# A change to a kernel

A Trainium2 kernel in raw Bass. Each change is traced through the code before it is run; then its result is given, and at the end why.

## The inputs

From the reference program:

~~~python
D_MODEL = 1024
BATCH = 1
SEQ = 256
DEPTH = 2
MLA_HEADS = 8
MLA_NOPE = 64
MLA_ROPE = 32
MLA_V = 64
MLA_Q_RANK = 768
MLA_KV_RANK = 256
DSA_HEADS = 4
DSA_DIM = 64
IDX_HEADS = 8
IDX_DIM = 32
DSA_TOPK_MAX = 256
RET_HEADS = 4
RET_DK = 64
RET_DV = 64
RET_CHUNK = 128
D_FF = 4 * D_MODEL
ROPE_THETA = 10000.0
EPS = 1e-6
Q_BLOCK = 128
MIX_WIDTH = MLA_HEADS * MLA_V + DSA_HEADS * DSA_DIM + RET_HEADS * RET_DV
MLA_COLS = (MLA_Q_RANK, MLA_KV_RANK, MLA_ROPE)
DSA_COLS = (DSA_HEADS * DSA_DIM, DSA_DIM, DSA_DIM, IDX_HEADS * IDX_DIM, IDX_DIM, IDX_HEADS)
RET_COLS = (RET_HEADS * RET_DK, RET_HEADS * RET_DK, RET_HEADS * RET_DV, RET_HEADS * RET_DV)
SPLITS = MLA_COLS + DSA_COLS + RET_COLS
IN_WIDTH = sum(SPLITS)
DEPTH_2 = 1
ATT_PATTERNS = ((128, 1), (512, 4), (2048, 16))
N_ATT_GROUPS = 3
HEADS_PER_GROUP = 4
ATT_HEADS = N_ATT_GROUPS * HEADS_PER_GROUP
HEAD_DIM = 64
ATT_WIDTH = ATT_HEADS * HEAD_DIM
ATT_OUT_WIDTH = HEADS_PER_GROUP * HEAD_DIM
RWKV_HEADS = 8
def setup_inputs(seed=0):
    out = dict(first_inputs(seed))
    for name, value in second_inputs(seed + 1).items():
        if name != "x":
            out[name + "_2"] = value
    return out
def setup_inputs(seed=0):
    import zlib
    import numpy as np
    out = dict(_drawn_inputs(seed))
    spreads = {}
    factors = {'q_norm_gain_2': 3.31,
     'k_norm_gain_2': 5.541,
     'rwkv_ln_b_2': 4.073,
     'b_group_router_2': 56.13,
     'b_expert_router_2': 3.072}
    for name, (base, spread) in spreads.items():
        noise = np.random.default_rng([zlib.crc32(name.encode()), seed]).standard_normal(out[name].shape)
        drawn = base * np.exp(spread * noise) if base else spread * noise
        out[name] = jnp.asarray(drawn.astype(out[name].dtype))
    for name, factor in factors.items():
        out[name] = (out[name] * factor).astype(out[name].dtype)
    return out
~~~

## The kernel

This version passes the check below. Parts that the changes do not touch are left out, as marked.

~~~python
from contextlib import ExitStack
import numpy as np
import concourse.bass as bass
import concourse.mybir as mybir
from concourse.alu_op_type import AluOpType as ALU
F32 = mybir.dt.float32
F32R = mybir.dt.float32r
ACT = mybir.ActivationFunctionType
AX = mybir.AxisListType
def col_blocks(width):
    return [(c, min(512, width - c)) for c in range(0, width, 512)]
P = 128
SEQ, D = 256, 1024
T = SEQ // P
KD = D // P
# ... lines 16 to 18 left out
MLA_H, NOPE, ROPE, MLA_V = 8, 64, 32, 64
QK = NOPE + ROPE
Q_RANK, KV_RANK = 768, 256
DSA_H, DSA_E = 4, 64
IDX_H, IDX_E = 8, 32
TOPK = min(256, SEQ // 4)
RET_H, RET_E = 4, 64
D_FF = 4 * D
IN_COLUMNS = (("cq", Q_RANK), ("ckv", KV_RANK), ("kr", ROPE), ("aq", DSA_H * DSA_E), ("ak", DSA_E), ("av", DSA_E), ("qi", IDX_H * IDX_E),
# ... lines 28 to 39 left out
RW_H, RW_E = 8, 64
# ... lines 41 to 45 left out
EG, EPG, D_EXP = 4, 8, 512
NE = EG * EPG
# ... lines 48 to 50 left out
LEVELS = [2 ** i for i in range(1, 7)]
G_MIX, G_QKV, G_MLP, G_RET, N_GAIN = 0, 8, 16, 24, 26
SLOT = 4096
# ... lines 54 to 63 left out
        self.full, self.read = full, {"A": read_act, "V": read_dve}
        self.u, last, cnt = {}, {}, {"A": 0, "V": 0}
        for stage, i, bank, eng in plan:
# ... lines 67 to 71 left out
        self.n, self.cnt = len(self.u), cnt
class UnitView:
    def __init__(self, units, eng, psum, turn=None):
        self.U, self.e, self.ps, self.turn = units, eng, psum, turn
# ... lines 76 to 81 left out
    def bank(self, key):
        banks = self.U.u[key][1]
        return self.ps[:, banks[0]:banks[-1] + 1, :].rearrange("p b w -> p (b w)")
    def begin(self, key):
        prev = self.U.u[key][4]
        for eng in "AV":
            self._wait_count(eng, max((c for e, c in prev if e == eng), default=0))
        return self.bank(key)
# ... lines 90 to 93 left out
    def finish(self, key, ins):
        self.issued += 1
        assert self.U.u[key][0] == self.issued, (key, self.issued)
        ins.then_inc(self.U.full, 1)
    def wait_full(self, key):
        if self.U.u[key][0] > self.seen["full"]:
            self.seen["full"] = self.U.u[key][0]
            self.e.wait_ge(self.U.full, self.full_count(key))
        return self.bank(key)
    def emptied_by(self, key, ins, eng):
        n, bank, want, idx, _ = self.U.u[key]
# ... lines 105 to 112 left out
class RoundUnits:
    def __init__(self, full, read_act, read_dve, plan):
        self.full, self.read = full, {"A": read_act, "V": read_dve}
        self.u, cnt, last = {}, {"A": 0, "V": 0}, {}
        for key, bank, eng in plan:
            cnt[eng] += 1
            last[bank] = (eng, cnt[eng])
        self.cnt, self.n = dict(cnt), len(plan)
        seen, cnt = {}, {"A": 0, "V": 0}
        for key, bank, eng in plan:
            cnt[eng] += 1
            before = (*seen[bank], 0) if bank in seen else (*last[bank], 1)
            self.u[key] = (len(self.u) + 1, bank, eng, cnt[eng], before)
            seen[bank] = (eng, cnt[eng])
class RoundView:
    def __init__(self, units, eng, psum, body):
        self.U, self.e, self.ps, self.body = units, eng, psum, body
    def bank(self, key):
        return self.ps[:, self.U.u[key][1], :]
    def full_at(self, key, ago=0):
        return (self.body + (1 - ago)) * self.U.n + self.U.u[key][0]
    def begin(self, key):
        eng, idx, ago = self.U.u[key][4]
        self.e.wait_ge(self.U.read[eng], (self.body + (1 - ago)) * self.U.cnt[eng] + idx)
        return self.bank(key)
    def finish(self, key, ins):
        ins.then_inc(self.U.full, 1)
    def wait_full(self, key, ago=0):
        self.e.wait_ge(self.U.full, self.full_at(key, ago))
        return self.bank(key)
    def emptied_by(self, key, ins):
        ins.then_inc(self.U.read[self.U.u[key][2]], 1)
    def wait_emptied(self, key, ago=0):
        _, _, eng, idx, _ = self.U.u[key]
        self.e.wait_ge(self.U.read[eng], (self.body + (1 - ago)) * self.U.cnt[eng] + idx)
class Signal:
    def __init__(self, sem, per_turn):
        self.sem, self.per_turn = sem, per_turn
    def wait(self, eng, k, turn=None):
# ... lines 152 to 164 left out
        self.per, self.last = per, held
class SplitWeights:
# ... lines 167 to 182 left out
    def wait_loaded(self, eng, j, turn):
        mine = [i for i in range(self.n) if i % self.raws == j % self.raws]
        eng.wait_ge(self.loaded[j % self.raws], turn * (16 * len(mine)) + 16 * (mine.index(j) + 1))
    def wait_hi(self, eng, j, turn):
        eng.wait_ge(self.hi, turn * self.n + j + 1)
    def wait_lo(self, eng, j, turn, ago=0):
        order = self.lo_order[self.pieces[j][1]]
        eng.wait_ge(self.lo[self.pieces[j][1]], (turn + (self.looped - ago)) * len(order) + order.index(j) + 1)
    def wait_raw_free(self, eng, j, turn):
        ago, i = self.held_before(j, self.raws)
        if self.looped or not ago:
            self.wait_lo(eng, i, turn, ago)
    def wait_split_free(self, view, j, turn):
# ... lines 196 to 199 left out
        if unit is None:
            view.e.wait_ge(self.used, (turn + (self.looped - ago)) * len(self.used_order) + self.used_order.index(i) + 1)
        elif ago:
            view.e.wait_ge(self.U.full, turn * self.U.n + self.U.u[unit][0])
# ... lines 204 to 207 left out
GROUPS = [(True, t, (h, h + 2)) for t in range(T) for h in range(2)] + \
# ... lines 209 to 211 left out
IDX_UNITS = [(t, (h, h + 4)) for t in range(T) for h in range(IDX_H // 2)]
RET_UNITS = [(t, s, h) for t, s in ((0, 0), (1, 0), (1, 1)) for h in range(2)]
# ... lines 214 to 319 left out
def in_columns(w):
    ends = np.cumsum([0] + [n for _, n in IN_COLUMNS])
    at = {name: slice(ends[i], ends[i + 1]) for i, (name, _) in enumerate(IN_COLUMNS)}
# ... lines 323 to 338 left out
def piece_offsets(pieces, shape):
    at, out = 0, {}
    for name, _, _ in pieces:
        out[name] = at
        at += shape(name)[0] * shape(name)[1]
    return out, at
# ... lines 345 to 350 left out
EPT = 2
MOE_SLOTS = 3 * EPT
SLOTS_E = 64
PASSES = SEQ // SLOTS_E
# ... lines 355 to 360 stand in the diff
    for h in range(2):
        plan += [(("gate", h), 4, "A"), (("up", h), 5, "V"), (("hT", h), 4, "A"), (("gt", h), 6, "A"),
                 (("y", h, 0), 5, "V"), (("y", h, 1), 7, "V")]
    return plan + [(("gx", i), bank, "V") for i, bank in enumerate(GATHER_BANKS)]
def shape_tables():
# ... lines 366 to 370 left out
    for dim in (ROPE, DSA_E):
# ... lines 372 to 379 left out
    before, mid = (i[:, None] <= i[None, :]), (i < P // 2)[:, None]
# ... lines 381 to 403 left out
    c["places"] = np.tile(np.arange(SLOTS_E), (P, 1))
# ... lines 405 to 417 left out
def offsets(tables, names):
    at, out = 0, {}
# ... lines 420 to 423 left out
def program(nc, io, out):
    tables = shape_tables()
    with ExitStack() as ctx:
        def sb(name, words, rows=P):
            return ctx.enter_context(nc.sbuf_tensor(name, [rows, words], F32))
        def sem(name):
            return ctx.enter_context(nc.semaphore(name))
# ... lines 431 to 442 left out
        gains2 = sb("gains2", 3 * KD)
        stat = sb("stat", 96)
        stat2 = sb("stat2", 224)
        turns_i = ctx.enter_context(nc.sbuf_tensor("turns_i", [P, 2], mybir.dt.int32))
        rows_low = ctx.enter_context(nc.sbuf_tensor("rows_low", [P, T, D], F32R))
        with ExitStack() as first_block:
            def first_sb(name, shape, dtype=F32R):
                return first_block.enter_context(nc.sbuf_tensor(name, [P] + shape, dtype))
            arena1 = first_sb("arena1", [20368], F32)
            dsa_mask = first_sb("dsa_mask", [T, SEQ])
            eye_r = first_sb("eye_rounded", [P])
# ... lines 454 to 459 left out
        with ExitStack() as moe_rounded:
            moe_rounded.enter_context(nc.sbuf_tensor("under_y", [P, 29572], F32))
            y_parts = moe_rounded.enter_context(nc.sbuf_tensor("y_parts", [P, 2, D], F32R))
        with ExitStack() as moe_rounded:
            moe_rounded.enter_context(nc.sbuf_tensor("under_take", [P, 20784], F32))
            takeT = moe_rounded.enter_context(nc.sbuf_tensor("takeT", [P, SEQ], F32R))
        with ExitStack() as moe_rounded:
            moe_rounded.enter_context(nc.sbuf_tensor("under_rows", [P, 15936], F32))
            rows_high = moe_rounded.enter_context(nc.sbuf_tensor("rows_high", [P, T, D], F32R))
            moe_rounded.enter_context(nc.sbuf_tensor("under_pair", [P, 320], F32))
            take_pair = moe_rounded.enter_context(nc.sbuf_tensor("take_pair", [P, T, 2 * EPT, SLOTS_E], F32R))
        arena2 = sb("arena2", 29572)
        with ExitStack() as projections:
            def second_sb(name, shape, dtype=F32R):
                return projections.enter_context(nc.sbuf_tensor(name, [P] + shape, dtype))
# ... lines 475 to 481 left out
        psum = ctx.enter_context(nc.psum_tensor("psum", [P, 8, 512], F32))
# ... lines 483 to 485 left out
        def first(name):
# ... lines 487 to 502 left out
        qTm = area(12176, MLA_H * SEQ).rearrange("p (h s) -> p h s", h=MLA_H)
        kTm = area(14224, MLA_H * SEQ).rearrange("p (h s) -> p h s", h=MLA_H)
        dsaT = area(16272, 3 * SEQ).rearrange("p (c s) -> p c s", c=3)
        retT = area(17040, 4 * SEQ).rearrange("p (c s) -> p c s", c=4)
# ... lines 507 to 575 left out
        xe_pair = area(12352, 2 * KD * P).rearrange("p (j k n) -> p k j n", j=2, k=KD)
# ... lines 577 to 580 left out
        give = [area(18816 + 256 * j, T * P).rearrange("p (t j n) -> p t j n", t=T, j=EPT) for j in range(2)]
        gate_rows = area(19328, SEQ)
        place, gate_tab = (area(19584 + 272 * j, PASSES * NE * T + EPT * T).rearrange("p (e t) -> p e t", t=T) for j in range(2))
# ... lines 584 to 586 left out
        fullest = stat2[:, 192:196]
        turns_f = stat2[:, 196:197]
# ... lines 589 to 604 left out
        LW = SplitWeights(layer_pieces(), LU, raw_loaded, sem("weights_hi"), {"P": sem("weights_lo_pool"), "V": sem("weights_lo_dve")},
# ... lines 606 to 628 left out
        PW = SplitWeights(second_pieces(), SU, raw2_loaded, sem("weights2_hi"), {"P": sem("weights2_lo"), "V": sem("weights2_lo_dve")},
# ... lines 630 to 666 left out
        gate_ready = sem("gate_ready")
        EU = RoundUnits(sem("moe_unit_full"), sem("moe_emptied_act"), sem("moe_emptied_dve"), moe_plan())
        moe_loaded = [sem(f"moe_loaded{s}") for s in range(MOE_SLOTS)]
# ... lines 670 to 676 stand in the diff
        y_zero = sem("y_zero")
        FU = Units(sem("final_unit_full"), sem("final_emptied_act"), sem("final_emptied_dve"), [("acc", 2 * t + c, 2 * t + c, "VA"[t]) for c in range(2) for t in range(T)])
        def second_weight(name):
# ... lines 680 to 684 left out
            return io["w_out_2"][0, :, b * 512:b * 512 + 512].rearrange("(k p) n -> p k n", p=P), KD, 512
# ... lines 686 to 688 left out
        def second_slot(name):
            _, k, w = second_weight(name)
# ... lines 691 to 697 left out
        def piece_words(W, j):
            _, k, w = layer_weight(W.pieces[j][0], 0) if W is LW else second_piece(W.pieces[j][0])
            return k * w
        def split_low(W, eng, j, turn):
            n = piece_words(W, j)
            W.wait_hi(eng, j, turn)
# ... lines 704 to 716 left out
        def _(sp):
            sp.dma_start(shared_c[:], io["shared_c"]).then_inc(shared_loaded, 16)
            for l in range(DEPTH):
                for j, (name, _, _) in enumerate(LW.pieces):
                    LW.wait_raw_free(sp, j, l)
                    src, k, w = layer_weight(name, l)
                    sp.dma_start(LW.raw(j, k * w), src).then_inc(raw_loaded[j % RAWS], 16)
# ... lines 724 to 728 left out
            for j, (name, _, _) in enumerate(PW.pieces):
# ... lines 730 to 732 left out
                src, k, w = second_piece(name)
                sp.dma_start(PW.raw(j, k * w), src).then_inc(raw2_loaded[j % RAWS2], 16)
# ... lines 735 to 761 left out
            for name, _ in SW.blocks:
                s = SW.where[name][0]
                src, k, w = second_weight(name)
                sp.dma_start(slot(s, k * w).rearrange("p (k n) -> p k n", k=k), src).then_inc(slot_loaded[s], 16)
            def matrices(first_expert):
                for i, w in enumerate(("w_expert_gate_2", "w_expert_up_2", "w_expert_down_2")):
                    for j in range(EPT):
                        yield moe_slot[EPT * i + j], io[w][first_expert + j], EPT * i + j
# ... lines 770 to 774 left out
            for load in loads:
                units.wait_full(load[-1])
                if load is loads[0]:
# ... lines 778 to 782 left out
                    sp.wait_ge(xn2_low, 2)
                if load[0] == "R":
                    sp.dma_start(resident[load[1]], kept[load[1]]).then_inc(resident_loaded[load[1]], 16)
# ... lines 786 to 812 stand in the diff
                cols = slice(c * 512, (c + 1) * 512)
                sp.dma_start(out[0].rearrange("(t p) d -> p t d", p=P)[:, :, cols], y_out[:, :, cols]).then_inc(out_stored, 16)
            sp.wait_ge(out_stored, 32)
        def bridge(pe, units, key, n):
            bank = units.begin(key)
            for _ in range(n):
                pe.matmul(bank[:, 0:SEQ], ident, shared("causal")[:, 0:SEQ], start=True, stop=True)
        def transposes(pe, units, stage, src, js=range(4)):
# ... lines 821 to 833 left out
        def token_major(pe, units, key, lhs, w, ks=None):
            n, k = w.shape[2], w.shape[1]
            ks = ks or range(k)
# ... lines 837 to 842 left out
        def _(pe):
            def split_products(W, units, h, weight, turn):
# ... lines 845 to 848 left out
                def arrived(name):
                    j = W.index[name]
                    _, k, w = weight(name)
                    W.wait_lo(pe, j, turn)
                    return [W.part(j, which, k * w).rearrange("p (k n) -> p k n", k=k) for which in range(2)]
                def read(name, ins):
                    if W.pieces[W.index[name]][2] is None:
                        ins.then_inc(W.used, 1)
                def part(stage, name, cols, first_k, first, last, h=h, last_read=True):
                    w = arrived(name)
                    nk = w[0].shape[1]
# ... lines 860 to 870 left out
            pe.sem_inc(LU.full, LU.n)
            pe.sem_inc(LW.used, len(LW.used_order))
# ... lines 873 to 875 left out
            with pe.Fori(0, DEPTH) as l:
                units = UnitView(LU, pe, psum, l)
                product, arrived, read, part = split_products(LW, units, hTp, lambda name: layer_weight(name, l), l)
# ... lines 879 to 887 left out
                def retention_out(t):
                    bank = units.begin(("retO", t))
                    for h in range(RET_H):
                        mine = [i for i, u in enumerate(RET_UNITS) if (u[0], u[2]) == (t, h % 2)]
                        for i in mine:
                            s = RET_UNITS[i][1]
                            ins = pe.matmul(bank[:, h * RET_E:(h + 1) * RET_E], ret_s[i][:, h // 2 * P:(h // 2 + 1) * P],
                                            proj[:, s, C_RV + h * RET_E:C_RV + (h + 1) * RET_E],
                                            start=(i == mine[0]), stop=(i == mine[-1]))
                    units.finish(("retO", t), ins)
                def index_scores(units_of):
                    for i in units_of:
                        t, heads = IDX_UNITS[i]
                        bank, nk = units.begin(("idxS", i)), (t + 1) * P
                        for j, h in enumerate(heads):
                            r = slice(IDX_E * (h % 4), IDX_E * (h % 4 + 1))
# ... lines 904 to 922 stand in the diff
                    for c in range(len(GROUPS[g][2]) * (GROUPS[g][1] + 1)):
                        ins = pe.transpose(bank[:, c * P:(c + 1) * P], scores[g % 2][:, c * P:(c + 1) * P], ident)
                    units.finish(("PT", g), ins)
                def attend_values(g):
                    dsa, t, heads = GROUPS[g]
                    units.wait_emptied(("PT", g))
                    bank = units.begin(("O", g))
                    for j, h in enumerate(heads):
                        for s in range(t + 1):
                            c = j * (t + 1) + s
                            v = proj[:, s, C_AV:C_AV + DSA_E] if dsa else kv[:, s, h, NOPE:NOPE + MLA_V]
# ... lines 934 to 936 left out
                def turn_mix(j):
                    bank = units.begin(("mixT", j))
                    src = (mix_mla, mix_rest)[j // 2]
# ... lines 940 to 996 left out
                for t in range(T):
                    bank = units.begin(("retT", t))
                    for c in range(4):
                        ins = pe.transpose(bank[:, c * P:(c + 1) * P], proj[:, t, C_RQ + c * P:C_RQ + (c + 1) * P], ident)
# ... lines 1001 to 1018 stand in the diff
                retention_out(0)
                project_q(2, 0)
                turn_probs(0)
                turn_probs(1)
# ... lines 1023 to 1030 stand in the diff
                project_kv(1)
                turn_probs(2)
                turn_probs(3)
# ... lines 1034 to 1132 left out
            _, _, _, part2 = split_products(PW, units, hTp2, second_piece, 0)
# ... lines 1134 to 1190 left out
            for i in range(NA + 2):
                if i < NA:
                    t, hg = ATT_UNITS[i]
                    bank, nk = units.begin(("S", i)), (t + 1) * P
# ... lines 1195 to 1225 left out
            def turn_rw(js):
                for j in js:
                    t, src = j // 4, (bufA, bufB, bufK, bufR)[j % 4]
# ... lines 1229 to 1253 left out
            for t in range(T):
# ... lines 1255 to 1263 left out
                last = len(LEVELS) - 1
                for i in range(len(LEVELS)):
# ... lines 1266 to 1279 left out
                    for par in range(2):
                        n, m = 2 * t + par, core[par]
                        units.wait_emptied(("X", 8 * n + i), *([("TT", 8 * n + i)] if i else []))
# ... lines 1283 to 1346 left out
            def project_out2(t, c, ks):
                if ks[0] % 4 == 0:
                    units.wait_emptied(("mixT", 2 * t + ks[0] // 4))
# ... lines 1350 to 1410 left out
            def give_back(halves_, last=False):
                for c in halves_:
                    for t in range(T):
                        for part in range(2):
                            ins = pe.matmul(final.bank(("acc", 2 * t + c)), takeT[:, t * P:(t + 1) * P], y_parts[:, part, c * 512:(c + 1) * 512],
                                            start=False, stop=(last and part == 1))
                        if last:
# ... lines 1418 to 1420 left out
            pe.wait_ge(take_ready, 1)
            for i, bank in enumerate(GATHER_BANKS):
# ... lines 1423 to 1429 stand in the diff
                    if (at, s) in RESIDENT:
                        j = RESIDENT[at, s]
# ... lines 1432 to 1439 stand in the diff
                    give_back(range(2))
                for i, stage in enumerate(("gate", "up")):
                    if last and stage == "up":
                        give_rows_before()
                    w = [arrived(EPT * i + j, KD) for j in range(EPT)]
                    bank = units.begin((stage, h))
# ... lines 1446 to 1453 stand in the diff
                units.wait_emptied(("up", h))
                bank = units.begin(("hT", h))
                for f in range(D_EXP // P):
# ... lines 1457 to 1475 stand in the diff
                        bank = units.begin(("gx", i))
                        units.finish(("gx", i), gather(i, bank))
            first_body = written_out(pe)
            with pe.Fori(0, first_body) as body:
                for h in range(2):
                    turn(body, h)
            for at in WRITTEN_OUT:
                turn(first_body + (at - WRITTEN_OUT[0]) // 2, at % 2, at)
            units = RoundView(EU, pe, psum, first_body + (len(WRITTEN_OUT) // 2 - 1))
# ... lines 1485 to 1509 left out
        def high_transposed(act, units, stage, gain, h, ready, js=range(4)):
            for j in js:
                bank = units.wait_full((stage, j))
                for kk in range(2):
                    k, g = 2 * j + kk, gain(2 * j + kk)
                    src = bank[:, kk * SEQ:(kk + 1) * SEQ]
                    ins = act.activation(h[:, 0, k, :], src, ACT.Copy, **({} if g is None else {"scale": g}))
                ins.then_inc(ready.sem, 1)
        def low_transposed(dve, units, stage, nth, gain, h, ready, turn, js=range(4), before=0):
            for i, j in enumerate(js):
                bank = units.wait_full((stage, j))
                ready.wait(dve, 4 * nth + before + i + 1, turn)
                for kk in range(2):
                    k, g = 2 * j + kk, gain(2 * j + kk)
                    src, hi, lo = bank[:, kk * SEQ:(kk + 1) * SEQ], h[:, 0, k, :].bitcast(F32), h[:, 1, k, :]
# ... lines 1525 to 1529 left out
        def high_parts(act, W, units, turn):
            done = [0]
            def split_high(n):
                for j in range(done[0], min(n + 1, W.n)):
                    w = piece_words(W, j)
                    W.wait_loaded(act, j, turn)
                    W.wait_split_free(units, j, turn)
# ... lines 1537 to 1540 left out
        def _(act):
            act.dma_start(gains[:], io["gains"][0]).then_inc(gains_loaded, 16)
            act.dma_start(gains2[:, 0:3 * KD], io["gains2"]).then_inc(gains2_loaded, 16)
            act.wait_ge(consts_set, 1)
            with act.Fori(0, DEPTH) as l:
# ... lines 1546 to 1565 left out
                def rectify(units_of):
                    for i in units_of:
                        t, heads = IDX_UNITS[i]
                        bank, n = units.wait_full(("idxS", i)), len(heads) * (t + 1) * P
# ... lines 1570 to 1572 left out
                def exponentials(g):
                    nk = (GROUPS[g][1] + 1) * P
                    bank = units.wait_full(("S", g))
# ... lines 1576 to 1581 left out
                    act.sem_inc(probs_ready.sem, 1)
# ... lines 1583 to 1594 left out
                for t in range(T):
                    bank = units.wait_full(("dsaT", t))
# ... lines 1597 to 1623 left out
                for t in range(T):
                    bank = units.wait_full(("retT", t))
# ... lines 1626 to 1643 left out
                act.activation(ret_rstd, ret_var, ACT.Sqrt, bias=eps_c, scale=1.0 / RET_E).then_inc(ret_std_ready.sem, 1)
# ... lines 1645 to 1652 left out
                for j in range(4):
                    bank = units.wait_full(("mlaT", 4 + j))
                    dst = kTm[0:NOPE, 4 * (j % 2):4 * (j % 2) + 4, j // 2 * P:(j // 2 + 1) * P]
# ... lines 1656 to 1740 left out
            for j in range(6):
                dst = (qT, kT)[j // 3][:, 2 * (j % 3):2 * (j % 3) + 2, :].rearrange("p c s -> p (c s)")
                empty(("qkT", j), dst, 512)
            act.wait_ge(preproc_done, 1)
            for i in range(NA + 1):
# ... lines 1746 to 1754 left out
                if i < NA:
                    n = GRP * (ATT_UNITS[i][0] + 1) * P
                    act.wait_ge(att_max, i + 1)
                    act.activation(att_s[i % 2][:, 0:n], units.wait_full(("S", i))[:, 0:n], ACT.Exp,
# ... lines 1759 to 1761 left out
                    act.sem_inc(att_exp, 1)
# ... lines 1763 to 1811 left out
            units.wait_full(("rank", T))
            act.wait_ge(fills_ready, 1)
# ... lines 1814 to 1820 stand in the diff
                    bank = units.wait_full(("y", h, c), ago)
                    act.activation(y_parts[:, 0, c * 512:(c + 1) * 512], bank, ACT.Copy, scale=gate_slot).then_inc(y_high, 1)
            bodies = act.value_load(turns_i[0:1, 0:1], min_val=TURNS // 2, max_val=TURNS // 2 * PASSES)
            with act.Fori(0, bodies) as body:
                units = RoundView(EU, act, psum, body)
# ... lines 1826 to 1859 left out
        def _(pool):
            pool.sem_inc(LW.lo["P"], len(LW.lo_order["P"]))
            pool.sem_inc(pool_started, 1)
            pool.wait_ge(x_loaded, 16)
            pool.sem_inc(x_done.sem, 2 * T)
            for l in range(DEPTH):
# ... lines 1866 to 1886 left out
                rotate(pool, *halves(heads_of(C_RQ, C_RV, RET_E)), *angles(RET_E), pool_tmp).then_inc(ret_roped.sem, 1)
# ... lines 1888 to 1904 left out
            for n, (t, par) in enumerate(CORE):
# ... lines 1906 to 1910 left out
                pool.tensor_tensor(m["TT"], m["TT"], eye, ALU.add).then_inc(core_start, 1)
        @block.vector
        def _(dve):
# ... lines 1914 to 1916 left out
            dve.sem_inc(LW.lo["V"], len(LW.lo_order["V"]))
# ... lines 1918 to 1921 left out
            dve.tensor_tensor(gains2[:, 2 * KD:3 * KD], gains2[:, 2 * KD:3 * KD], gains2[:, 0:KD], ALU.mult).then_inc(gain_product, 1)
            for l in range(DEPTH):
# ... lines 1924 to 1936 left out
                def index_scores(t):
                    nk = (t + 1) * P
# ... lines 1939 to 1957 left out
                def select_keys(t, rounds):
                    nk = (t + 1) * P
# ... lines 1960 to 1969 left out
                def negative_max(g):
                    dsa, t, heads = GROUPS[g]
                    nk, nh = (t + 1) * P, len(heads)
                    bank = units.wait_full(("S", g))[:, 0:nh * nk].rearrange("p (h k) -> p h k", h=nh)
# ... lines 1974 to 1982 left out
                def attend_out(g):
                    dsa, t, heads = GROUPS[g]
                    bank, nh = units.wait_full(("O", g)), len(heads)
                    step = heads[1] - heads[0]
                    dst = (mix_rest if dsa else mix_mla)[:, t, 0:512].rearrange("p (h e) -> p h e", e=MLA_V)
# ... lines 1988 to 2020 left out
                dve.tensor_scalar(rstd[:, 0:T], rstd[:, 0:T], QK ** -0.5, None, ALU.mult).then_inc(rstd_q_ready.sem, 1)
# ... lines 2022 to 2026 left out
                    units.emptied_by(("retS", i), dve.tensor_tensor(
                        ret_s[i].rearrange("p (h s) -> p h s", h=2), bank[:, 0:2 * P].rearrange("p (h s) -> p h s", h=2),
                        decay[:, t - s, h0:RET_H:2, :], ALU.mult), "V")
# ... lines 2030 to 2254 left out
            for i in range(NA + 2):
                if i < NA:
                    t, hg = ATT_UNITS[i]
                    nk = (t + 1) * P
                    m = rowmax[:, i % 2:i % 2 + 1]
                    dve.tensor_reduce(m, units.wait_full(("S", i))[:, 0:GRP * nk], AX.X, ALU.max)
# ... lines 2261 to 2281 left out
            def head_norm(t, step):
# ... lines 2283 to 2294 left out
                elif step == 2:
                    dve.tensor_reduce(var, sq, AX.X, add).then_inc(gn_ss, 1)
# ... lines 2297 to 2311 left out
            def gate_rw(u):
# ... lines 2313 to 2317 left out
                dve.tensor_tensor(a, a, g, add).then_inc(mixed, 1)
            every = lambda name: second(name).unsqueeze(1).to_broadcast([P, PAIRS, P])
            for t in range(T):
                for par in range(2):
# ... lines 2322 to 2325 left out
                    for name, dst, mask in (("NT", "NT", "minus_strict"), ("N", "T", "minus_level1"), ("Mak", "Mak", "minus_strict"),
                                            ("Mrb", "Mrb", "incl"), ("Mrk", "Mrk", "incl")):
                        bank = four((name, n))
                        units.emptied_by((name, n), dve.tensor_tensor(m[dst], bank, every(mask), mul), "V")
                        if n == 0 and name == "Mrb":
                            gate_att(1)
                        if name == "N":
                            dve.drain()
                            dve.sem_inc(core_masked, 1)
# ... lines 2335 to 2339 left out
                        units.emptied_by(key, dve.tensor_tensor(core[par]["X"], bank, level, mul), "V")
# ... lines 2341 to 2346 left out
                        units.emptied_by(key, dve.tensor_tensor(a, bank, a, add), "V")
                    if t == 1:
                        head_norm(0, i)
                if t:
                    dve.sem_inc(o_ready, 1)
# ... lines 2352 to 2358 left out
                    units.emptied_by(key, dve.tensor_copy(bufA[:, t, 4 * RW_E * i:4 * RW_E * (i + 1)], bank), "V")
# ... lines 2360 to 2374 left out
            dve.sem_inc(o_ready, 1)
# ... lines 2376 to 2385 left out
            def inverse_root(t):
# ... lines 2387 to 2389 left out
                dve.sem_inc(rstd2_ready, 1)
# ... lines 2391 to 2434 left out
            dve.tensor_tensor(shifted_g, glog, best.unsqueeze(2).to_broadcast([P, T, EG]), sub).then_inc(route_max, 1)
# ... lines 2436 to 2464 left out
            places = second("places")
            def take_rows(turn):
# ... lines 2467 to 2469 left out
                for t in range(T):
                    for j in range(2 * EPT):
                        at, g = place_now[:, j, t:t + 1], gate_now[:, j, t:t + 1]
                        dve.tensor_scalar(take_pair[:, t, j, :], places, at, None, ALU.is_equal)
                        ins = dve.tensor_scalar(give[j // EPT][:, t, j % EPT, :], places, at, g, ALU.is_equal, mul)
                return ins
            for t in range(T):
                dve.tensor_scalar(place[:, 0:NE, t], taken[:, t, :], -1.0, None, add)
            dve.drain()
            for t in range(T):
# ... lines 2480 to 2485 stand in the diff
            dve.tensor_scalar(best, diff, 1.0, None, add)
            dve.drain()
            dve.tensor_tensor(total, total, best, mul)
# ... lines 2489 to 2493 left out
            dve.tensor_tensor(hot1, hot1, first1.unsqueeze(2).to_broadcast([P, T, EPG]), mul)
            dve.tensor_tensor(hot2, hot2, second1.unsqueeze(2).to_broadcast([P, T, EPG]), mul)
            dve.drain()
            dve.tensor_tensor(hot1, hot1, hot2, add)
            dve.drain()
            for t in range(T):
                for q_ in range(PASSES):
                    dve.tensor_tensor(gate_tab[:, q_ * NE:(q_ + 1) * NE, t].rearrange("p (g e) -> p g e", g=EG), spread_g(t), spread_e(hot1, t), mul)
# ... lines 2502 to 2531 stand in the diff
                units.wait_emptied(("gate", h))
                units.emptied_by(("up", h), dve.tensor_tensor(hid, bank, silu_g, mul))
                units.wait_emptied(("gt", h))
                if h == 1 and not last:
                    units.wait_full(("gt", 1))
                    take_rows(body * 2 + 2).then_inc(take_ready, 1)
                for c in range(2):
                    bank = units.wait_full(("y", h, c))
                    dve.wait_ge(y_high, body * 4 + (2 * h + c + 1))
# ... lines 2541 to 2547 left out
            first_body = written_out(dve)
# ... lines 2549 to 2590 left out
~~~

## The check

Each version is built for the chip and then run in the instruction-level simulator with its race detector on. The run must end, and the outputs must be finite and agree with the reference within bounds. A version can fail by a data race, a semaphore race, a deadlock, NaN or inf, wrong values, a read of memory that it has not written, or a refusal by the build. The simulator fills memory that was never written with NaN and refuses most reads of bytes that still belong to an earlier tile.

## Change 1, to the kernel above

~~~diff
--- before.py
+++ after.py
@@ -355,6 +355,8 @@
 TURNS = NE // EPT
 RESIDENT = {(TURNS // 2, 0): 0, (TURNS // 2 + 2, 0): 1, (TURNS // 2 + 4, 0): 2, (TURNS // 2 + 6, 0): 3}
 WRITTEN_OUT = range(TURNS // 2, TURNS)
+FIRST_PARTS = (4, 2, 4)
+LAST_PARTS = (2, 2, 4)
 GATHER_BANKS = (4, 6, 5, 7)
 def moe_plan():
     plan = []
@@ -670,7 +672,10 @@
         resident_loaded = [sem(f"resident_loaded{j}") for j in range(4)]
         fills_ready = sem("fills_ready")
         taken_ready = sem("taken_ready")
-        places_ready = sem("places_ready")
+        turns_ready, first_given = sem("turns_ready"), sem("first_given")
+        part_done = sem("part_done")
+        part_loaded = [sem(f"part_loaded{i}") for i in range(3)]
+        last_loaded = [[sem(f"last_loaded{i}_{q_}") for q_ in range(parts - 1)] for i, parts in enumerate(LAST_PARTS)]
         take_ready = sem("take_ready")
         first_gathered = sem("first_gathered")
         y_high = sem("y_high")
@@ -786,27 +791,49 @@
                 else:
                     dst, src, s = first_turn[load[0]]
                     sp.dma_start(dst, src).then_inc(moe_loaded[s], 16)
-            sp.wait_ge(places_ready, 1)
+            sp.wait_ge(turns_ready, 1)
             stage_of = lambda s, half: (("gate", half), ("up", half), ("y", half, 1))[s // EPT]
             def next_matrices(first_expert, read, half):
                 for dst, src, s in matrices(first_expert):
                     if s % EPT == 0:
                         read.wait_full(stage_of(s, half))
                     sp.dma_start(dst, src).then_inc(moe_loaded[s], 16)
-            next_matrices(EPT, RoundView(EU, sp, psum, 0), 0)
+            first = RoundView(EU, sp, psum, 0)
+            freed = 0
+            for i, parts in enumerate(FIRST_PARTS):
+                n = SLOT // parts
+                for q_ in range(parts):
+                    if q_ < parts - 1:
+                        freed += 1
+                        sp.wait_ge(part_done, freed)
+                    else:
+                        first.wait_full(stage_of(EPT * i, 0))
+                    for dst, src, s in list(matrices(EPT))[EPT * i:EPT * (i + 1)]:
+                        arrived = part_loaded[i] if q_ < parts - 1 else moe_loaded[s]
+                        sp.dma_start(dst[:, q_ * n:(q_ + 1) * n], src[:, q_ * n:(q_ + 1) * n]).then_inc(arrived, 16)
             with sp.Fori(1, written_out(sp)) as body:
                 next_matrices(body % (TURNS // 2) * (2 * EPT), RoundView(EU, sp, psum, body - 1), 1)
                 next_matrices(body % (TURNS // 2) * (2 * EPT) + EPT, RoundView(EU, sp, psum, body), 0)
             first_body = written_out(sp)
-            for turn in WRITTEN_OUT:
+            def wait_slot_free(turn, s):
+                before = turn - 2 if (turn - 1, s) in RESIDENT else turn - 1
+                ahead = before // 2 - WRITTEN_OUT[0] // 2
+                read = RoundView(EU, sp, psum, first_body + max(ahead, 0))
+                read.wait_full(stage_of(s, before % 2), int(ahead < 0))
+            for turn in WRITTEN_OUT[:-1]:
                 for dst, src, s in matrices(turn * EPT):
                     if (turn, s) in RESIDENT:
                         continue
-                    before = turn - 2 if (turn - 1, s) in RESIDENT else turn - 1
-                    ahead = before // 2 - WRITTEN_OUT[0] // 2
-                    read = RoundView(EU, sp, psum, first_body + max(ahead, 0))
-                    read.wait_full(stage_of(s, before % 2), int(ahead < 0))
+                    wait_slot_free(turn, s)
                     sp.dma_start(dst, src).then_inc(moe_loaded[s], 16)
+            for i, parts in enumerate(LAST_PARTS):
+                n = SLOT // parts
+                for q_ in range(parts):
+                    for dst, src, s in list(matrices((TURNS - 1) * EPT))[EPT * i:EPT * (i + 1)]:
+                        if q_ == 0:
+                            wait_slot_free(TURNS - 1, s)
+                        arrived = last_loaded[i][q_] if q_ < parts - 1 else moe_loaded[s]
+                        sp.dma_start(dst[:, q_ * n:(q_ + 1) * n], src[:, q_ * n:(q_ + 1) * n]).then_inc(arrived, 16)
             stored = UnitView(FU, sp, psum)
             for c in range(2):
                 stored.wait_emptied(*(("acc", 2 * t + c) for t in range(T)))
@@ -904,19 +931,30 @@
                             ins = pe.matmul(bank[:, j * nk:(j + 1) * nk], idxT[r, h // 4, t * P:(t + 1) * P],
                                             idxT[r, 2, 0:nk], start=True, stop=True)
                         units.finish(("idxS", i), ins)
-                def attend_scores(g):
+                def masked_bank(g):
                     dsa, t, heads = GROUPS[g]
                     bank, nk = units.begin(("S", g)), (t + 1) * P
                     hidden = dsa_mask[:, t, 0:nk] if dsa else causal_r[:, T * P - nk:T * P]
-                    for j, h in enumerate(heads):
-                        if dsa:
-                            r = slice(DSA_E * (h % 2), DSA_E * (h % 2 + 1))
-                            qT_, kT_ = dsaT[r, h // 2, t * P:(t + 1) * P], dsaT[r, 2, 0:nk]
-                        else:
-                            qT_, kT_ = qTm[0:QK, h, t * P:(t + 1) * P], kTm[0:QK, h, 0:nk]
-                        pe.matmul(bank[:, j * nk:(j + 1) * nk], qT_, kT_, start=True, stop=False)
-                        ins = pe.matmul(bank[:, j * nk:(j + 1) * nk], eye_r[:], hidden, start=False, stop=True)
-                    units.finish(("S", g), ins)
+                    pe.matmul(bank[:, 0:len(heads) * nk].rearrange("p (h k) -> p h k", k=nk), eye_r[:],
+                              hidden.unsqueeze(1).to_broadcast([P, len(heads), nk]), start=True, stop=False)
+                    return bank
+                def add_scores(g, j, bank):
+                    dsa, t, heads = GROUPS[g]
+                    h, nk = heads[j], (t + 1) * P
+                    if dsa:
+                        r = slice(DSA_E * (h % 2), DSA_E * (h % 2 + 1))
+                        qT_, kT_ = dsaT[r, h // 2, t * P:(t + 1) * P], dsaT[r, 2, 0:nk]
+                    else:
+                        qT_, kT_ = qTm[0:QK, h, t * P:(t + 1) * P], kTm[0:QK, h, 0:nk]
+                    return pe.matmul(bank[:, j * nk:(j + 1) * nk], qT_, kT_, start=False, stop=(j == len(heads) - 1))
+                def attend_scores(*groups):
+                    banks = [masked_bank(g) for g in groups]
+                    last = len(GROUPS[groups[0]][2]) - 1
+                    for j in range(last + 1):
+                        for g, bank in zip(groups, banks):
+                            ins = add_scores(g, j, bank)
+                            if j == last:
+                                units.finish(("S", g), ins)
                 def turn_probs(g):
                     probs_ready.wait(pe, g + 1, l)
                     bank = units.begin(("PT", g))
@@ -1001,18 +1039,20 @@
                     units.finish(("retT", t), ins)
                 project_q(0, 1)
                 units.wait_emptied(*(("retT", t) for t in range(T)))
-                for i, (t, s, h0) in enumerate(RET_UNITS):
-                    bank = units.begin(("retS", i))
-                    r = slice(RET_E * h0, RET_E * (h0 + 1))
-                    for j, h in enumerate((h0, h0 + 2)):
-                        ins = pe.matmul(bank[:, j * P:(j + 1) * P], retT[r, 2 + h // 2, s * P:(s + 1) * P],
-                                        retT[r, h // 2, t * P:(t + 1) * P], start=True, stop=True)
-                    units.finish(("retS", i), ins)
+                for i in range(0, len(RET_UNITS), 2):
+                    t, s, _ = RET_UNITS[i]
+                    pair = [(i + h0, h0, units.begin(("retS", i + h0))) for h0 in range(2)]
+                    for j in range(2):
+                        for u, h0, bank in pair:
+                            r = slice(RET_E * h0, RET_E * (h0 + 1))
+                            ins = pe.matmul(bank[:, j * P:(j + 1) * P], retT[r, 2 + j, s * P:(s + 1) * P],
+                                            retT[r, j, t * P:(t + 1) * P], start=True, stop=True)
+                            if j:
+                                units.finish(("retS", u), ins)
                 project_q(1, 0)
                 units.wait_emptied(*(("dsaT", t) for t in range(T)))
                 mask_ready.wait(pe, 1, l)
-                attend_scores(0)
-                attend_scores(1)
+                attend_scores(0, 1)
                 project_q(1, 1)
                 units.wait_emptied(*(("retS", i) for i in range(len(RET_UNITS))))
                 units.wait_emptied(("proj", 5 * T), ("proj", 5 * T + 1))
@@ -1023,8 +1063,7 @@
                 retention_out(1)
                 project_q(2, 1)
                 mask_ready.wait(pe, 2, l)
-                attend_scores(2)
-                attend_scores(3)
+                attend_scores(2, 3)
                 project_kv(0)
                 attend_values(0)
                 attend_values(1)
@@ -1423,7 +1462,7 @@
                 gather(i, psum[:, bank, :]).then_inc(first_gathered, 1)
             pe.sem_inc(EU.full, EU.n)
             pe.wait_ge(y_zero, 1)
-            pe.wait_ge(places_ready, 1)
+            pe.wait_ge(turns_ready, 1)
             def turn(body, h, at=None):
                 units, last = RoundView(EU, pe, psum, body), at == TURNS - 1
                 def arrived(s, k):
@@ -1432,8 +1471,23 @@
                         pe.wait_ge(resident_loaded[j], 16)
                         return resident[j].rearrange("p (k n) -> p k n", k=k)
                     kept_before = sum(r == s and t < at for t, r in RESIDENT) if at else 0
-                    pe.wait_ge(moe_loaded[s], body * 32 + (16 * h + 16 - 16 * kept_before))
+                    if at is None and h == 1:
+                        pe.wait_ge(part_loaded[s // EPT], 16 * EPT * (FIRST_PARTS[s // EPT] - 1))
+                    if not last:
+                        pe.wait_ge(moe_loaded[s], body * 32 + (16 * h + 16 - 16 * kept_before))
                     return moe_slot[s].rearrange("p (k n) -> p k n", k=k)
+                def part_arrived(i, k, ks):
+                    parts = LAST_PARTS[i]
+                    if last and k * parts % ks == 0:
+                        if k * parts // ks < parts - 1:
+                            pe.wait_ge(last_loaded[i][k * parts // ks], 16 * EPT)
+                        else:
+                            for s in range(EPT * i, EPT * (i + 1)):
+                                kept_before = sum(r == s and t < at for t, r in RESIDENT)
+                                pe.wait_ge(moe_loaded[s], body * 32 + (16 * h + 16 - 16 * kept_before))
+                def part_read(i, k, ks, ins):
+                    if (k + 1) * FIRST_PARTS[i] % ks == 0 and k + 1 < ks:
+                        ins.then_inc(part_done, 1)
                 def give_rows_before():
                     units.wait_emptied(("gt", 1 - h), 1 - h)
                     units.wait_emptied(("y", 1 - h, 1), 1 - h)
@@ -1446,8 +1500,10 @@
                     for k in range(KD):
                         if h == 0 and stage == "gate" and k % 2 == 0:
                             units.wait_emptied(("gx", k // 2), 1)
+                        part_arrived(i, k, KD)
                         for j in range(EPT):
                             ins = pe.matmul(bank[half(j), :], xe[h][:, k, half(j)], w[j][:, k, :], start=(k == 0), stop=(k == KD - 1))
+                        part_read(i, k, KD, ins)
                     units.finish((stage, h), ins)
                 if not last:
                     give_rows_before()
@@ -1457,19 +1513,23 @@
                     ins = pe.transpose(bank[:, f * P:(f + 1) * P], hid[:, f * P:(f + 1) * P], ident)
                 units.finish(("hT", h), ins)
                 bank = units.begin(("gt", h))
+                pe.wait_ge(first_given, 1)
                 for i, a in enumerate((give[h], take[h].bitcast(F32))):
                     for t in range(T):
                         ins = pe.transpose(bank[:, i * SEQ + t * P:i * SEQ + (t + 1) * P], a[:, t, :, :].rearrange("p j n -> p (j n)"), ident)
                 units.finish(("gt", h), ins)
                 w = [arrived(2 * EPT + j, D_EXP // P) for j in range(EPT)]
                 units.wait_emptied(("hT", h))
-                for c in range(2):
-                    bank = units.begin(("y", h, c))
-                    for f in range(D_EXP // P):
+                banks = [units.begin(("y", h, 0)), units.bank(("y", h, 1))]
+                for f in range(D_EXP // P):
+                    part_arrived(2, f, D_EXP // P)
+                    for c, bank in enumerate(banks):
                         for j in range(EPT):
                             ins = pe.matmul(bank[half(j), :], hidT[:, f, half(j)], w[j][:, f, c * 512:(c + 1) * 512],
                                             start=(f == 0), stop=(f == D_EXP // P - 1))
-                    units.finish(("y", h, c), ins)
+                        if f == D_EXP // P - 1:
+                            units.finish(("y", h, c), ins)
+                    part_read(2, f, D_EXP // P, ins)
                 if h == 1 and not last:
                     pe.wait_ge(take_ready, body + 2)
                     for i in range(len(GATHER_BANKS)):
@@ -1814,7 +1874,7 @@
             act.activation(takeT[:].rearrange("p (t n) -> p t n", t=T), zeros.unsqueeze(1).to_broadcast([P, T, P]), ACT.Copy)
             act.activation(y_parts[:].rearrange("p i (k n) -> p (i k) n", n=P), zeros.unsqueeze(1).to_broadcast([P, 2 * KD, P]),
                            ACT.Copy).then_inc(y_zero, 1)
-            act.wait_ge(places_ready, 1)
+            act.wait_ge(turns_ready, 1)
             act.sem_inc(EU.read["A"], EU.cnt["A"])
             def high_rows(units, h, ago):
                 for c in range(2):
@@ -2480,6 +2540,22 @@
                 for j in range(2 * EPT):
                     ins = dve.tensor_scalar(take_pair[:, t, j, :], places, place[:, j, t:t + 1], None, ALU.is_equal)
             ins.then_inc(take_ready, 1)
+            for q_ in range(1, PASSES):
+                dve.tensor_scalar(fullest[:, q_:q_ + 1], fullest[:, 0:1], q_ * SLOTS_E + 0.5, float(TURNS // 2), ALU.is_gt, mul)
+            dve.drain()
+            dve.tensor_reduce(turns_f, fullest[:, 1:PASSES], AX.X, add)
+            dve.drain()
+            dve.tensor_scalar(turns_i[:, 0:1], turns_f, float(TURNS // 2), None, add)
+            dve.tensor_scalar(turns_i[:, 1:2], turns_f, float(TURNS // 2 - len(WRITTEN_OUT) // 2), None, add)
+            dve.drain()
+            dve.sem_inc(turns_ready, 1)
+            def gathered(i, bank):
+                norm2 = gains2[:, KD + 2 * i:KD + 2 * i + 2].unsqueeze(2).unsqueeze(3).to_broadcast([P, 2, 2, P])
+                return dve.tensor_tensor(xe_pair[:, 2 * i:2 * i + 2, :, :], bank.rearrange("p (k j n) -> p k j n", k=2, j=2), norm2, mul)
+            dve.sem_inc(EU.read["V"], EU.cnt["V"] - len(GATHER_BANKS))
+            for i, bank in enumerate(GATHER_BANKS):
+                dve.wait_ge(first_gathered, i + 1)
+                gathered(i, psum[:, bank, :]).then_inc(EU.read["V"], 1)
             dve.wait_ge(route_exp, 1)
             dve.tensor_reduce(total, shifted_g, AX.X, add)
             dve.wait_ge(pair_exp, 1)
@@ -2502,30 +2578,15 @@
             dve.drain()
             for t in range(T):
                 for j in range(2 * EPT):
-                    dve.tensor_scalar(give[j // EPT][:, t, j % EPT, :], places, place[:, j, t:t + 1], gate_tab[:, j, t:t + 1], ALU.is_equal, mul)
+                    ins = dve.tensor_scalar(give[j // EPT][:, t, j % EPT, :], places, place[:, j, t:t + 1], gate_tab[:, j, t:t + 1], ALU.is_equal, mul)
+            ins.then_inc(first_given, 1)
             for t in range(T):
                 for q_ in range(1, PASSES):
                     dve.tensor_scalar(place[:, q_ * NE:(q_ + 1) * NE, t], taken[:, t, :], -1.0 - q_ * SLOTS_E, None, add)
             dve.memset(place[:, PASSES * NE:, :], -1.0)
             dve.memset(gate_tab[:, PASSES * NE:, :], 0.0)
-            for q_ in range(1, PASSES):
-                dve.tensor_scalar(fullest[:, q_:q_ + 1], fullest[:, 0:1], q_ * SLOTS_E + 0.5, float(TURNS // 2), ALU.is_gt, mul)
-            dve.drain()
-            dve.tensor_reduce(turns_f, fullest[:, 1:PASSES], AX.X, add)
-            dve.drain()
-            dve.tensor_scalar(turns_i[:, 0:1], turns_f, float(TURNS // 2), None, add)
-            dve.tensor_scalar(turns_i[:, 1:2], turns_f, float(TURNS // 2 - len(WRITTEN_OUT) // 2), None, add)
-            dve.drain()
-            dve.sem_inc(places_ready, 1)
-            dve.wait_ge(places_ready, 1)
-            def gathered(i, bank):
-                norm2 = gains2[:, KD + 2 * i:KD + 2 * i + 2].unsqueeze(2).unsqueeze(3).to_broadcast([P, 2, 2, P])
-                return dve.tensor_tensor(xe_pair[:, 2 * i:2 * i + 2, :, :], bank.rearrange("p (k j n) -> p k j n", k=2, j=2), norm2, mul)
-            for i, bank in enumerate(GATHER_BANKS):
-                dve.wait_ge(first_gathered, i + 1)
-                gathered(i, psum[:, bank, :])
-            dve.drain()
-            dve.sem_inc(EU.read["V"], EU.cnt["V"])
+            dve.drain()
+            dve.wait_ge(turns_ready, 1)
             def turn(body, h, at=None):
                 units, last = RoundView(EU, dve, psum, body), at == TURNS - 1
                 bank = units.wait_full(("up", h))
~~~

### Trace

1. Hunks in order.
 - Constants `FIRST_PARTS = (4, 2, 4)` and `LAST_PARTS = (2, 2, 4)`.
 - Semaphores: `places_ready` goes; `turns_ready`, `first_given`, `part_done`, three `part_loaded` and 1+1+3 `last_loaded` come.
 - SP: turn 1's matrices and the last turn's are loaded into `moe_slot` in column parts.
 - PE scores: one broadcast mask matmul opens the S bank, then scores are added; groups 0/1 and 2/3 interleave. `retS` units interleave in pairs.
 - PE turns: part waits, `part_done` increments, a `first_given` wait, and the two y banks interleaved with one `begin`.
 - ACT: waits `turns_ready`.
 - DVE: the turn count and first gather move ahead of the gates; `EU.read["V"]` rises in steps.

2. Parts for turn 1. A slot is `"p (k n) -> p k n"`, 4096 words. Gate: k=8, n=512, a quarter is 1024 words, two k. `(k + 1) * FIRST_PARTS[i] % ks == 0 and k + 1 < ks` fires at k=1,3,5. Up with two parts fires at k=3. Down, k=4, n=1024, fires at f=0,1,2. That is 7 per turn, in the order gate, up, down. SP's `freed` runs 1-3, 4, 5-7 in the same order, and each final part waits the stage's full count. Does one increment cover both experts' reads? It hangs on the last `ins` after the j loop (and the c loop for down), and the Trainium skill's TensorE page states that MATMULs complete in program order. Later turns only raise `part_done` past 7; the increments come from one engine in order, so a value of at least n always includes the first n. Closed.

3. Arrival in turn 1. `part_loaded[0]` gets 3 parts × 2 experts × 16 = 96; the wait is `16 * EPT * (FIRST_PARTS[s // EPT] - 1)` = 96. For up it is 32 and for down 96. Each is the complete sum, so no partial DMA increments can meet it, which is the danger the DMA page warns of. The final part adds 16 to `moe_loaded[s]`, so that count keeps its old value, 32 at body 0, h=1. In later bodies the part wait is already met. The first turn-1 call is inside the Fori: `first_body` is at least 8 - 4 = 4.

4. Last turn, at=15, h=1. `arrived` skips its wait, and `part_arrived` supplies it. Gate: k=0 waits `last_loaded[0][0]` ≥ 32, k=4 waits `moe_loaded` of both slots. Down: f=0,1,2 wait the three part semaphores, f=3 `moe_loaded`. The part boundaries, 2048 and 1024 words, match k=4 and each f. Slot 0 skipped turns 8, 10, 12, 14, and `kept_before` still subtracts four loads. Turn 15 has no RESIDENT key, so no early return skips this. On SP, `wait_slot_free` precedes part 0 of each slot; slot 0 uses turn 13 since (14, 0) is resident. Later parts follow on the same queue after that wait. Closed.

5. Are the sliced operands legal? `src[:, q_ * n:(q_ + 1) * n]` needs a source of 128 × 4096. The declaration of `io` is left out; the source is copied whole to `moe_slot[s]`, which PE views as `p (k n)`, and is indexed directly by expert, whereas `io["w_out_2"][0, ...]` keeps a depth index. That indicates a prepared partition-major layout. `first = RoundView(...)` makes `first` local in SP's function, hiding the table helper `def first(name)`. Printed SP lines do not call that helper; lines 735 to 761 are left out.

6. Scores. With start=True, `masked_bank` writes all columns of the group, then each head adds with start=False. The PSUM page says the first clears the bank's bits and sets the bits of its columns, so later heads accumulate. Previously each head's own start cleared the bank; now one start per bank is issued. Sum values are the same mask plus product. Width for DSA: 2 × 256 = 512, one bank. The MLA group list is left out. Is the moving operand legal? A zero step is only a later dimension of the pattern; dim 0 stays 128 partitions.

7. Interleaving groups 0 and 1: heads (0,2) use rows 0-63, heads (1,3) rows 64-127. Different row tiles in one bank would collide per the PSUM page, and both `begin` calls precede either `finish`. If S0 and S1 shared a bank, the second `begin` would wait for a read of a unit not finished. The LU plan is left out; `scores[g % 2]` shows double buffering but does not prove the banks. No printed line shows a shared bank. `finish` order is g, then g+1, matching the `issued` assertion. For `retS`, h = h0 + 2j gives h // 2 = j, so the slices `2 + j` and `j` reproduce the old operands; finish order is i, i+1.

8. The dropped y `begin`. V readers per body: up 1, y0 2, y1 3, up 4, y0 5, y1 6, gx 7-10. For h=0 in body b, `begin(("y",0,0))` waits V ≥ 10(b+1)+1, above gx3's 10 from the previous round, which bank 7 needs. For h=1 it waits 10(b+1)+4, above y(0,1)'s 3. ACT's read of that bank is covered too: DVE waits `y_high` before its own read and emptying. The two accumulations sit in banks 5 and 7, and the experts in separate 64-partition halves. Closed.

9. Stepped gather. DVE adds 10 - 4 = 6, then 7, 8, 9, 10 from completed instructions. Banks (4, 6, 5, 7): gate begins at V ≥ 7 (bank 4), and k=0,2,4,6 wait 7,8,9,10 before `xe_pair` columns 2i, 2i+1. Up needs 9 (bank 5), gt needs 8 (bank 6). No read precedes its write. The previous-round wait for y(1,1) needs 6 and is met by the initial increment.

10. What `places_ready` covered. Turns: `turns_i` is written, then `dve.drain()`, then `sem_inc(turns_ready)`. First take rows: `take_ready`. First give rows: PE's `first_given` wait stands before the gt transposes, and the increment is on the last give write. Later place and gate tables are read by DVE's own `take_rows`, after the added `dve.drain()`. `fullest[:, 0:1]` is written in unprinted lines; a drain follows the place loop before the moved code. `gathered` is defined before all uses.

11. Can the new order deadlock? DVE waits `first_gathered` before the gates; PE produces it after `take_ready`, already incremented by DVE. PE's gt waits `first_given`, which DVE reaches before its turn loop, needing `route_exp` and `pair_exp` from ACT; printed `route_max` precedes both. No cycle is visible.

12. Earlier turn start lets ACT and PE write turn buffers while DVE still forms gates. `xe_pair` spans 12352-14399, and give, gate_rows and tables start at 18816. Places of routing scratch and `silu_g` are left out, so an alias is possible but not shown.

13. Weighing. No certain fault was found. The riskiest printed access is `units.bank(("y", h, 1))` without `begin`, closed by the V count in y0's `begin`; the next is the early give read, closed by `pe.wait_ge(first_given, 1)`. Remaining doubt is a data race through unseen buffer aliasing or banks. The forecast is a pass.

Verdict before the run: it passes the check (chance of passing: 77 in 100).

### Result

The version passed the check. It also gave the right result on a Trainium2 chip.

## Why change 1 passed

A near version failed with a semaphore race:

~~~text
SemaphoreRace: PE (I-5808) waits for semaphore $233 last_loaded4 >= 16, which can be met by SP (I-690) (incremented it to 16) and also by SP (I-695) (incremented it to 48): on hardware the wait may pass after either.
~~~

From that version to this one (the hunks that bear on the fault; 2 others are left out):

~~~diff
--- before.py
+++ after.py
@@ -675,6 +675,6 @@
         turns_ready, first_given = sem("turns_ready"), sem("first_given")
         part_done = sem("part_done")
-        part_loaded = [sem(f"part_loaded{i}") for i in range(MOE_SLOTS)]
-        last_loaded = [sem(f"last_loaded{i}") for i in range(MOE_SLOTS)]
+        part_loaded = [sem(f"part_loaded{i}") for i in range(3)]
+        last_loaded = [[sem(f"last_loaded{i}_{q_}") for q_ in range(parts - 1)] for i, parts in enumerate(LAST_PARTS)]
         take_ready = sem("take_ready")
         first_gathered = sem("first_gathered")
@@ -833,5 +833,5 @@
                         if q_ == 0:
                             wait_slot_free(TURNS - 1, s)
-                        arrived = last_loaded[s] if q_ < parts - 1 else moe_loaded[s]
+                        arrived = last_loaded[i][q_] if q_ < parts - 1 else moe_loaded[s]
                         sp.dma_start(dst[:, q_ * n:(q_ + 1) * n], src[:, q_ * n:(q_ + 1) * n]).then_inc(arrived, 16)
             stored = UnitView(FU, sp, psum)
@@ -1480,8 +1480,8 @@
                     parts = LAST_PARTS[i]
                     if last and k * parts % ks == 0:
-                        for s in range(EPT * i, EPT * (i + 1)):
-                            if k * parts // ks < parts - 1:
-                                pe.wait_ge(last_loaded[s], 16 * (k * parts // ks + 1))
-                            else:
+                        if k * parts // ks < parts - 1:
+                            pe.wait_ge(last_loaded[i][k * parts // ks], 16 * EPT)
+                        else:
+                            for s in range(EPT * i, EPT * (i + 1)):
                                 kept_before = sum(r == s and t < at for t, r in RESIDENT)
                                 pe.wait_ge(moe_loaded[s], body * 32 + (16 * h + 16 - 16 * kept_before))
~~~

The tightest place is the last turn, where SP loads the down matrices in four parts and does not wait for one part to land before it issues the next: `if q_ == 0:` guards only the first part of each slot, and only for the slot to be free. Several DMAs for one slot can therefore be in flight while PE wants only the first.

The near version counted a slot's early parts on one semaphore, `last_loaded[s]`, and PE waited for `16 * (k * parts // ks + 1)`. Slot 4 belongs to the down stage, with three early parts, 48 in all. The message says that `last_loaded4 >= 16` can be met by I-690 (to 16) or I-695 (to 48): likely the first and third parts of slot 4. The rule is in the message and in the Trainium skill's DMA page: engines finish independently, so increments of a later DMA can fill an earlier one's count.

Here `arrived = last_loaded[i][q_]` gives each early part its own semaphore. Only the two experts' DMAs raise it, and `pe.wait_ge(last_loaded[i][k * parts // ks], 16 * EPT)` waits for 32, their whole sum, so no partial count passes. The final part adds 16 to `moe_loaded[s]`. The slot's earlier load was already consumed: `wait_slot_free(TURNS - 1, s)` waits for PE's product that read it.

The trace in hindsight. The forecast was right. Steps 3 and 4 decided it: step 3 stated that a complete sum leaves no partial increments to meet a wait, and step 4 recounted `last_loaded[0][0]` at 32 and the three separate down semaphores. Step 4 did not say that one shared semaphore per slot would have raced, and step 13 ranked the y bank without its own `begin` as the riskiest place instead.

Steps 5, 7, 11 and 12 leaned on left-out lines: the layout of `io`, the banks of the S units, where `route_exp` and `pair_exp` come from, and buffer aliasing. The simulator pass settles those doubts for this program in the simulator; the chip run shows a right result there.

To carry over. When a load is split into parts that are consumed one by one, check that each wait is for the whole sum of the DMAs that can be in flight on its semaphore, or that every increment it does not count is ordered after the wait or after the increments it counts; where neither holds, give each separately awaited part its own semaphore.
